# A change to a kernel

A Trainium2 kernel in raw Bass. Each change is traced through the code before it is run; then its result is given, and at the end why.

## The inputs

From the reference program:

~~~python
D_MODEL = 1024
BATCH = 1
SEQ = 512
DEPTH = 2
DEC_BATCH = 1
DEC_SEQ = 32
PAST_LEN = 512
CHUNK = 64
EPS = 1e-6
N_AB = (DEPTH + 1) // 2
N_C = DEPTH // 2
H_A = D_MODEL // 256
DK_A = 128
DV_A = 128
CONV_W = 4
A_QK = H_A * DK_A
A_V = H_A * DV_A
CONV_DIM = 2 * A_QK + A_V
H_B = D_MODEL // 256
HD_B = 128
B_W = H_B * HD_B
FOX_QBLK = 128
HQ_C = D_MODEL // 64
HKV_C = HQ_C // 4
G_C = HQ_C // HKV_C
HD_C = 64
WINDOW = 128
NB_C = WINDOW // CHUNK
H_X = 4
HD_X = 128
MEM_LEN = 256
D_FF = 4 * D_MODEL
AB_IN = CONV_DIM + A_V + 2 * H_A + 3 * B_W + H_B
AB_MIX = A_V + B_W
C_IN = (HQ_C + 2 * HKV_C) * HD_C
C_MIX = HQ_C * HD_C
kernel_name = 'hybrid_stream_gdn_fox_swa_step'
~~~

The reference program's inputs, by name, type and shape:

~~~text
x_prompt: float32 [1, 512, 1024]
mem_prompt: float32 [1, 256, 1024]
x_sample: float32 [1, 32, 1024]
state_gdn: float32 [1, 1, 4, 128, 128]
state_gdn_conv: float32 [1, 1, 3, 1536]
cache_fox_k: float32 [1, 1, 512, 4, 128]
cache_fox_v: float32 [1, 1, 512, 4, 128]
cache_fox_logf: float32 [1, 1, 512, 4]
cache_swa_k: float32 [1, 1, 128, 4, 64]
cache_swa_v: float32 [1, 1, 128, 4, 64]
cache_mem_k: float32 [2, 1, 256, 4, 128]
cache_mem_v: float32 [2, 1, 256, 4, 128]
g_mix: float32 [2, 1024]
w_in_ab: float32 [1, 1024, 3596]
conv_w_a: float32 [1, 4, 1536]
a_log_a: float32 [1, 4]
dt_bias_a: float32 [1, 4]
onorm_g_a: float32 [1, 128]
f_bias_b: float32 [1, 4]
w_out_ab: float32 [1, 1024, 1024]
w_in_c: float32 [1, 1024, 1536]
sinks_c: float32 [1, 16]
w_out_c: float32 [1, 1024, 1024]
g_mem: float32 [2, 1024]
w_xkv: float32 [2, 1024, 1024]
g_cross: float32 [2, 1024]
w_xq: float32 [2, 1024, 512]
w_xo: float32 [2, 512, 1024]
g_mlp: float32 [2, 1024]
w_up: float32 [2, 1024, 4096]
w_down: float32 [2, 4096, 1024]
g_final: float32 [1024]
~~~

## The kernel

This version passes the check below. Parts that the changes do not touch are left out, as marked.

~~~python
import concourse.bass as bass
from concourse import mybir
from contextlib import ExitStack
def build_program(nc, t):
    f32, f32r = mybir.dt.float32, mybir.dt.float32r
    ALU, ACT, AX = mybir.AluOpType, mybir.ActivationFunctionType, mybir.AxisListType
    D = t["x_prompt"].shape[2]
    NPT = t["x_prompt"].shape[1]
    NS = t["x_sample"].shape[1]
    N = NPT + NS
    HALF = N // 2
    KT = D // 128
    H = t["state_gdn"].shape[2]
    HD = 128
# ... lines 15 to 22 left out
    MEM = t["mem_prompt"].shape[1]
    DFF = t["w_up"].shape[2]
    NB = DFF // D
    TT = NPT // 128
# ... lines 27 to 29 left out
    TOK = [(j, 128 * j, 128) for j in range(TT)] + [(TT, NPT, NS)]
    UPAD = PAD + NPT + PAD + NS
    GATES = 3 * H
    LIN = {}
    order = [("in_a", 8, 2), ("in_b", 6, 2)]
# ... lines 35 to 40 left out
    DRAINED = {}
    for name, panels, tpp in order:
        LIN[name] = (p, q, panels, tpp)
        DRAINED[name] = d
        p, q, d = p + panels, q + panels * tpp, d + panels * tpp // (2 if name[:3] == "mlp" else 1)
    PANELS = p
    def last_tile(name):
# ... lines 48 to 53 stand in the diff
    STORES_TOTAL = 2 + 2 * NTOK + 2 + 2 + 4 + 4 + NTOK
    ctx = ExitStack()
    with ctx:
        def sem(name):
            return ctx.enter_context(nc.semaphore(name))
        cursor = [(nc.sbuf_base + 31) // 32 * 32]
        def place(name, shape, dt=f32, at=None):
            size = 4
            for n in shape[1:]:
                size *= n
            size = (size + 31) // 32 * 32
            if at is None:
                at = cursor[0]
                cursor[0] += size
            return nc.alloc_sbuf_tensor_at(name, shape, dt, offset=at)
        x = place("x", [128, KT, N])
        xh_at = cursor[0]
        xh = place("xh", [128, KT, N], f32r)
        xl_at = cursor[0]
        xl = place("xl", [128, KT, N], f32r)
        stage = [place(f"stage{s}", [128, 2048]) for s in range(2)]
        wh = [place(f"wh{s}", [128, 2048], f32r) for s in range(2)]
        wl = [place(f"wl{s}", [128, 2048], f32r) for s in range(2)]
        rstd = place("rstd", [128, N])
        acc_at = cursor[0]
        acc = place("acc", [128, N])
        sq_at = cursor[0]
        sq = place("sq", [128, 2, N])
        probs = place("probs", [128, 3, N], at=acc_at)
        ident = place("ident", [128, 128])
        ones = place("ones", [128, 128])
# ... lines 85 to 98 left out
        eps_col = place("eps_col", [128, 1])
# ... lines 100 to 105 left out
        mem_ss = place("mem_ss", [128, 2])
        mem_rs = place("mem_rs", [128, 2])
        ARENA = cursor[0]
        peak = [ARENA]
        def arena(*parts):
            out, at = [], ARENA
            for part in parts:
                name, shape = part[0], part[1]
                dt = part[2] if len(part) > 2 else f32
                out.append(place(name, shape, dt, at=at))
                size = 4
                for n in shape[1:]:
                    size *= n
                at += (size + 31) // 32 * 32
            peak[0] = max(peak[0], at)
            return out
# ... lines 122 to 129 left out
        size = 4 * KT * GATES
# ... lines 131 to 137 left out
        at = ARENA + 4 * (NCONV * UPAD + H * N)
        at = (at + 31) // 32 * 32
        ka_at = at
# ... lines 141 to 147 left out
        def more(name, shape, dt=f32):
# ... lines 149 to 154 left out
        G = more("G", [128, NTOK, GATES])
# ... lines 156 to 158 left out
        peak[0] = max(peak[0], after_gates[0])
        gat = [ka_at]
        def gbuf(name, shape):
            b = place(name, shape, f32, at=gat[0])
            size = 4
# ... lines 164 to 172 left out
        S = gbuf("S", [128, 3, H, 128])
# ... lines 174 to 189 stand in the diff
        y_rows, yT = arena(("y_rows", [128, NTOK, D]), ("yT", [128, KT, N]))
        assert peak[0] <= nc.sbuf_usable_end, (peak[0], nc.sbuf_usable_end)
        LP = ctx.enter_context(nc.psum_tensor("LP", [128, 4, 512], f32))
        MP = ctx.enter_context(nc.psum_tensor("MP", [128, 4, 512], f32))
        def column(row):
            return cols[:, row:row + 1]
        def gain(norm, k):
            return column(norm * KT + k)
# ... lines 198 to 203 left out
        product_done = sem("product_done")
        drained = sem("drained")
        x_loaded, par_loaded, mask_done = sem("x_loaded"), sem("par_loaded"), sem("mask_done")
        param_turned, param_ready = sem("param_turned"), sem("param_ready")
        x_turned, x_done = sem("x_turned"), sem("x_done")
        sq_ready, sq_used, xh_ready, xs_ready = sem("sq_ready"), sem("sq_used"), sem("xh_ready"), sem("xs_ready")
        stat_done, rstd_ready = sem("stat_done"), sem("rstd_ready")
        act_step, dve_step, pe_step = sem("act_step"), sem("dve_step"), sem("pe_step")
        stored = sem("stored")
        relu_ready, hh_ready, hsq_ready, h_ready, down_mul = (sem("relu_ready"), sem("hh_ready"),
                                                              sem("hsq_ready"), sem("h_ready"), sem("down_mul"))
# ... lines 215 to 218 left out
        tr_ready, pt_ready, o_ready, oh_ready, ol_ready = (sem("tr_ready"), sem("pt_ready"), sem("o_ready"),
                                                           sem("oh_ready"), sem("ol_ready"))
# ... lines 221 to 224 left out
        mem_loaded, mem_act, mem_dve, mem_pe = sem("mem_loaded"), sem("mem_act"), sem("mem_dve"), sem("mem_pe")
# ... lines 226 to 228 left out
        arena_free = sem("arena_free")
        rows_pe, rows_act = sem("rows_pe"), sem("rows_act")
        head_sq, head_sum, head_ln, head_exp, head_mul = (sem("head_sq"), sem("head_sum"), sem("head_ln"),
                                                          sem("head_exp"), sem("head_mul"))
# ... lines 233 to 235 left out
        s_zero, low_done = sem("s_zero"), sem("low_done")
# ... lines 237 to 327 left out
        STORES = [0]
        block = ctx.enter_context(nc.Block())
# ... lines 330 to 342 left out
        def _(sp):
# ... lines 344 to 366 left out
            def first_pair(name, kt=KT):
                src = loads_of(name)
                load(0, src(0), kt, LIN[name][0])
                load(1, src(1), kt, LIN[name][0] + 1)
            def rest(name, kt=KT):
                p0, _, panels, _ = LIN[name]
                src = loads_of(name)
                if panels > 2:
                    with sp.Fori(1, panels // 2) as i:
                        load(0, src(2 * i), kt, p0 + 2 * i)
                        load(1, src(2 * i + 1), kt, p0 + 2 * i + 1)
            def product(name, kt=KT):
                first_pair(name, kt)
                rest(name, kt)
            def mlp(l):
                p0 = LIN[f"mlp{l}"][0]
                up_v = t["w_up"][l].rearrange("(k p) n -> p k n", p=128)
                dn_v = t["w_down"][l].rearrange("(k p) n -> p k n", p=128)
                with sp.Fori(0, NB) as b:
                    for i in range(4):
# ... lines 387 to 402 stand in the diff
                mlp(l)
            first_pair("in_a")
            sp.wait_ge(x_done, KT)
            w = t["w_in_ab"][0].rearrange("(k p) n -> p k n", p=128)
            sp.dma_start(w_gate[:, :, 0:2 * H], w[:, :, 16 * 128:16 * 128 + 2 * H]).then_inc(gate_in, 16)
# ... lines 408 to 411 left out
            p0 = LIN["in_b"][0]
# ... lines 413 to 415 left out
            first_pair("out0")
            sp.wait_ge(product_done, LIN["out0"][1])
# ... lines 418 to 429 stand in the diff
        def _(pool):
            n = [0]
            def step(inst):
                inst.then_inc(mask_done, 1)
                n[0] += 1
                pool.wait_ge(mask_done, n[0])
# ... lines 436 to 465 left out
            for n_, s in enumerate(LEVELS):
                part = level[:, n_, :].rearrange("p (b r c) -> p b r c", r=2, c=s)[:, :, 1, :]
# ... lines 468 to 471 left out
            with pool.Fori(0, PANELS // 2) as i:
                for s in range(2):
                    pool.wait_ge(w_hi, 2 * i + s + 1)
                    pool.tensor_tensor(wl[s][:, :], stage[s][:, :], wh[s][:, :].bitcast(f32), ALU.subtract
# ... lines 476 to 510 stand in the diff
                    with pe.Fori(1, panels // 2) as i:
                        one_pair(name, i, X, None, kt, halves)
            def product(name, X, ready, kt=KT, halves=TOKENS, after_first=None):
                one_pair(name, 0, X, ready, kt, halves, after_first)
                rest(name, X, kt, halves)
            def stat(n):
                def go():
                    pe.wait_ge(sq_used, KT * (n + 1))
                    if n:
                        pe.wait_ge(rstd_ready, n)
                    for half, (a, b) in enumerate(TOKENS):
                        mm = pe.matmul(MP[:, half, 0:HALF], ones[:, :], acc[:, a:b], start=True, stop=True)
                    mm.then_inc(stat_done, 1)
                return go
            XS = (xh, xl)
            def attention(name, also=lambda i: None):
                u0, count = GROUP[name]
                def scores(u):
                    U = UNITS[u]
# ... lines 530 to 581 left out
            for k in range(KT):
                if k >= 2:
                    pe.wait_ge(x_done, k - 1)
                for j, a, P in TOK:
                    mm = pe.transpose(LP[:, 2 * (k % 2) + j // TT, (a % NPT):(a % NPT) + P],
                                      x_rows[0:P, j, 128 * k:128 * k + 128], ident[0:P, 0:P])
# ... lines 588 to 594 stand in the diff
            for k in range(KT):
                for n_, (w, X) in enumerate(((wgh, xh), (wgh, xl), (wgl, xh))):
# ... lines 597 to 650 left out
            pe.wait_ge(drained, last_tile("in_b"))
# ... lines 652 to 745 left out
            def recurrence(name, j):
# ... lines 747 to 772 left out
                else:
                    if j and c == 0:
                        pe.wait_ge(rec_act, j)
                    for h in range(H):
                        o = MP[:, 2, P * h + c * C:P * h + c * C + C]
                        pe.matmul(o, S[:, old, h, :], qe[:, par, h, r], start=True, stop=False, skip_group_check=True)
                        mm = pe.matmul(o, vnew[r, h, :], AT[r, par, h, r], start=False, stop=True,
                                       skip_group_check=True)
                mm.then_inc(rec_pe, 1)
            for j in range(NTOK + 1):
                for what in delta_order(j):
# ... lines 784 to 786 left out
                        recurrence(what[1], j - 1)
# ... lines 788 to 819 stand in the diff
                        mm = pe.transpose(LP[:, h // 2, 256 * (h % 2) + 128 * c:256 * (h % 2) + 128 * c + 128],
# ... lines 821 to 828 stand in the diff
                mlp(l)
            def mlp_block(l, b, after_first):
                P_ = LIN[f"mlp{l}"][0] + 8 * b
                relus, downs = KT * NB * l + KT * b, DRAINED[f"mlp{l}"] + KT * b
                def free(k):
                    if k < 2:
                        return drained, downs - 1 + k
# ... lines 836 to 851 stand in the diff
                mm = pe.transpose(LP[:, 0, 128 * c:128 * c + 128], kc_rows[:, 128 * c:128 * c + 128], ident[:, :])
# ... lines 853 to 876 left out
        def _(act):
            n = [0]
            def step(inst):
                inst.then_inc(act_step, 1)
                n[0] += 1
            def settled():
                act.wait_ge(act_step, n[0])
# ... lines 884 to 886 left out
            def split(s, need):
                act.wait_ge(w_loaded[s], need)
                act.copy(wh[s][:, :], stage[s][:, :]).then_inc(w_hi, 1)
            def splits(p0, t0, tpp, i):
# ... lines 891 to 909 stand in the diff
                dst = rstd[:, :].rearrange("p (a n) -> p a n", a=2)
                step(act.activation(dst, src, ACT.Ln, bias=eps_col[:, :], scale=1.0 / D))
                settled()
                if squared:
                    act.activation(rstd[:, :], rstd[:, :], ACT.Exp, scale=-1.0).then_inc(rstd_ready, 1)
                else:
                    act.activation(rstd[:, :], rstd[:, :], ACT.Exp, scale=-0.5).then_inc(rstd_ready, 1)
            def attention(name, also=lambda i: None):
                u0, count = GROUP[name]
                def exps(u):
                    U = UNITS[u]
# ... lines 921 to 943 left out
                def high(u):
                    U = UNITS[u]
# ... lines 946 to 955 left out
            act.preload_act_table_set("natural_log_exp_and_others")
# ... lines 957 to 963 stand in the diff
            act.wait_ge(gate_in, 16 * 3)
# ... lines 965 to 975 left out
            act.activation(Gb[:, :, 0:H], Gb[:, :, 0:H], ACT.Exp, scale=-1.0).then_inc(gate_act, 1)
# ... lines 977 to 979 left out
# ... lines 980 to 990 stand in the diff
                        act.wait_ge(turn_pe, j + 1)
                        act.copy(row, MP[0:P, j % 4, :]).then_inc(turn_act, 1)
                    for j, a, P in TOK:
                        row = k_out[:, j, :] if j < TT else k_out_s[:, :]
                        act.wait_ge(turn_act, j + 1)
                        dst = t["o_p_fox_k"][0, 0, a:a + P] if j < TT else t["o_s_fox_k"][0, 0]
# ... lines 997 to 1038 left out
                        act.wait_ge(drained, last_tile("in_b"))
# ... lines 1040 to 1116 left out
            store(t["o_p_gdn_state"][0, 0].rearrange("h k v -> k h v"), S[:, 0, :, :])
# ... lines 1118 to 1123 stand in the diff
                if 1 <= h <= H:
                    head_rstd(2 * H + h - 1, 1.0 / HD)
                if h >= 2:
# ... lines 1127 to 1148 stand in the diff
                settled()
                for i, o in ((0, "o_p_mem_k"), (1, "o_p_mem_v")):
                    store(t[o][l, 0].rearrange("(c p) h d -> p c (h d)", p=128), kv_n[:, :, 512 * i:512 * i + 512])
# ... lines 1152 to 1165 stand in the diff
                    for m in range(2):
                        k = 2 * i + m
                        T = t0 + 16 * b + k
                        hcount = KT * NB * l + KT * b + k
                        act.wait_ge(product_done, T + 1)
                        if not (isinstance(hcount, int) and hcount < 2):
                            act.wait_ge(hsq_ready, hcount - 1)
                            act.wait_ge(hh_ready, hcount - 1)
                        act.activation(rel[:, k % 2, :].rearrange("p (a n) -> p a n", a=2),
                                       LP[:, 2 * (k % 2):2 * (k % 2) + 2, 0:HALF], ACT.Relu).then_inc(relu_ready, 1)
                        act.wait_ge(relu_ready, hcount + 1)
# ... lines 1177 to 1197 stand in the diff
            act.copy(kcT[:, :, :].rearrange("p c n -> p (c n)"), LP[:, 0, 0:256]).then_inc(cc_act, 1)
            for j, a, P in TOK:
# ... lines 1200 to 1203 left out
                if j >= TT - 1:
                    act.wait_ge(cc_act, 1 + j + 1)
                    for nm_, src in (("k", kc_out[0:P, j % 2, :]), ("v", v_cn[0:P, j, :])):
                        dst = t[f"o_{'p' if j < TT else 's'}_swa_{nm_}"][0, 0]
# ... lines 1208 to 1214 stand in the diff
                act.copy(y_rows[0:P, j, :].rearrange("p (b n) -> p b n", b=2), LP[0:P, 2 * (j % 2):2 * (j % 2) + 2, :]
# ... lines 1216 to 1220 left out
        def _(dve):
            n = [0]
            def step(inst):
                inst.then_inc(dve_step, 1)
                n[0] += 1
                return n[0]
            def after(count):
# ... lines 1228 to 1262 stand in the diff
                    U = UNITS[u]
# ... lines 1264 to 1274 left out
                        dve.tensor_scalar(nm[0:P, s, :], nm[0:P, s, :], U["scale"], None, ALU.mult
                                          ).then_inc(nm_ready, 1)
# ... lines 1277 to 1341 left out
            for k in range(KT):
                dve.wait_ge(x_turned, k + 1)
                dve.tensor_copy(x[:, k, 0:NPT], LP[:, 2 * (k % 2), 0:NPT])
                dve.tensor_copy(x[:, k, NPT:N], LP[:, 2 * (k % 2) + 1, 0:NS]).then_inc(x_done, 1)
            dve.wait_ge(param_turned, 1)
            dve.wait_ge(param_ready, 1)
            dve.wait_ge(x_turned, KT)
# ... lines 1349 to 1355 stand in the diff
            dve.wait_ge(rstd_ready, 1)
            ta = LIN["in_a"][1]
            def four_conv_rows(i):
                for m in range(4):
                    dve.wait_ge(product_done, ta + 4 * i + m + 1)
# ... lines 1361 to 1512 left out
            for h in range(H + 1):
                if h < H:
                    f = 2 * H + h
                    dve.wait_ge(head_exp, f + 1)
                    dve.scalar_tensor_tensor(out=o_a[:, h, :], in0=o_a[:, h, :], scalar=column(ONORM),
                                             in1=(rstd, acc)[f % 2][:, :], op0=ALU.mult, op1=ALU.mult
                                             ).then_inc(head_mul, 1)
                    dve.wait_ge(head_mul, f + 1)
                    dve.tensor_tensor(o_a[:, h, :], o_a[:, h, :], z[:, h, :], ALU.mult).then_inc(head_y, 1)
                if h:
                    dve.wait_ge(head_hi, h)
# ... lines 1524 to 1556 stand in the diff
                    dve.wait_ge(relu_ready, hcount + 1)
                    if not (isinstance(hcount, int) and hcount < 2):
                        dve.wait_ge(h_ready, hcount - 1)
                    dve.tensor_tensor(hsq[:, k % 2, :], rel[:, k % 2, :], rel[:, k % 2, :], ALU.mult
                                      ).then_inc(hsq_ready, 1)
                    dve.wait_ge(hsq_ready, hcount + 1)
                    dve.wait_ge(hh_ready, hcount + 1)
                    dve.tensor_tensor(hl[:, k, :], hsq[:, k % 2, :], hh[:, k, :].bitcast(f32), ALU.subtract
                                      ).then_inc(h_ready, 1)
                base = NORM_BASE[3 * l + 2]
                for k in range(KT):
                    dve.wait_ge(product_done, t0 + 16 * b + KT + k + 1)
                    count = KT * NB * l + KT * b + k
                    if not (isinstance(count, int) and count < 2):
                        dve.wait_ge(x_done, base + KT + KT * b + k - 1)
                    dve.tensor_tensor(two(dtmp[:, k % 2, :]), banks(k), two(rstd[:, :]), ALU.mult
# ... lines 1573 to 1585 stand in the diff
                dve.wait_ge(product_done, tc + m + 1)
                if m >= 8:
                    dst = (k_c, v_c)[(m - 8) // 2][:, m % 2, :]
                    dve.tensor_tensor(two(dst), banks(m), two(rstd[:, :]), ALU.mult).then_inc(drained, 1)
# ... lines 1590 to 1592 left out
                for h in (2 * m, 2 * m + 1):
                    slot, ho = (h // 8) * 4 + h % 4, (h % 2) * 64
                    inst = dve.scalar_tensor_tensor(
                        out=two(q_c[o:o + 64, slot, :]), in0=LP[ho:ho + 64, 2 * (m % 2):2 * (m % 2) + 2, 0:HALF],
                        scalar=HDC ** -0.5, in1=two(rstd[ho:ho + 64, :]), op0=ALU.mult, op1=ALU.mult)
# ... lines 1598 to 1604 stand in the diff
                                         op0=ALU.mult, op1=ALU.mult).then_inc(y_dve, 1)
# ... lines 1606 to 1617 left out
    _, np_, d = s["x_prompt"]
    ns = s["x_sample"][1]
    _, _, h, dk, dv = s["state_gdn"]
    cw, cdim = s["state_gdn_conv"][2:]
    win, hkv, hdc = s["cache_swa_k"][2:]
    depth, _, mem, hx, hdx = s["cache_mem_k"]
# ... lines 1624 to 1631 left out
    for name, shape in outs:
# ... lines 1633 to 1636 left out
~~~

## The check

Each version is built for the chip and then run in the instruction-level simulator with its race detector on. The run must end, and the outputs must be finite and agree with the reference within bounds. A version can fail by a data race, a semaphore race, a deadlock, NaN or inf, wrong values, a read of memory that it has not written, or a refusal by the build. The simulator fills memory that was never written with NaN and refuses most reads of bytes that still belong to an earlier tile.

## Change 1, to the kernel above

~~~diff
--- before.py
+++ after.py
@@ -48,6 +48,7 @@
         return DRAINED[name] + LIN[name][2] * LIN[name][3]
     PER_LAYER = (2 + NB) * KT
     NORM_BASE = [0, KT, 2 * KT, PER_LAYER, PER_LAYER + KT, PER_LAYER + 2 * KT, 2 * PER_LAYER]
+    LATE_FIRST = [4, 5, 6, 7, 0, 1, 2, 3]
     RES = {"out0": 1, "xo0": 2, "out1": 4, "xo1": 5}
     MASKS = 15 + 6 + 3 + 6 + 6 + 2 + 6 + 2
     GATE_LOGF = 6
@@ -174,16 +175,27 @@
         gsm = gbuf("gsm", [128, 2, 16])
         eg = gbuf("eg", [128, 2, 2, H])
         assert gat[0] <= gates_start
+        mem_at = [ka_at + 4 * H * N]
+        def membuf(name, shape, dt=f32):
+            b = place(name, shape, dt, at=mem_at[0])
+            size = 4
+            for n in shape[1:]:
+                size *= n
+            mem_at[0] += (size + 31) // 32 * 32
+            return b
+        m_rows = membuf("m_rows", [128, 2, D])
+        m_squares = place("m_squares", [128, D], at=mem_at[0])
+        mh, ml = membuf("mh", [128, KT, MEM], f32r), membuf("ml", [128, KT, MEM], f32r)
+        kx_rows, vx_rows = membuf("kx_rows", [128, 2, H * HD]), membuf("vx_rows", [128, 2, H * HD])
+        peak[0] = max(peak[0], mem_at[0])
         (q_c, k_c, v_c, v_cn, kc_out, kc_rows, vc_rows, kcT, PTC) = arena(
             ("q_c", [128, 8, N]), ("k_c", [128, 2, N]), ("v_c", [128, 2, N]),
             ("v_cn", [128, NTOK, HKV * HDC]), ("kc_out", [128, 2, HKV * HDC]),
             ("kc_rows", [128, HKV * HDC]), ("vc_rows", [128, HKV * HDC]), ("kcT", [128, 2, WIN]),
             ("PTC", [128, 2, 5 * 128]))
-        (m_rows, mh, ml, kvT, kv_n, q_x, kx_rows, vx_rows, kxT, PTX) = arena(
-            ("m_rows", [128, 2, D]), ("mh", [128, KT, MEM], f32r), ("ml", [128, KT, MEM], f32r),
+        (kvT, kv_n, q_x, kxT, PTX) = arena(
             ("kvT", [128, KT, MEM]), ("kv_n", [128, 2, D]), ("q_x", [128, H, N]),
-            ("kx_rows", [128, 2, H * HD]), ("vx_rows", [128, 2, H * HD]), ("kxT", [128, H, MEM]),
-            ("PTX", [128, 2, 5 * 128]))
+            ("kxT", [128, H, MEM]), ("PTX", [128, 2, 5 * 128]))
         hh, hl, rel, hsq, dtmp, rstd2 = arena(
             ("hh", [128, KT, N], f32r), ("hl", [128, KT, N], f32r), ("rel", [128, 2, N]),
             ("hsq", [128, 2, N]), ("dtmp", [128, 2, N]), ("rstd2", [128, N]))
@@ -387,16 +399,16 @@
                         load(i % 2, up_v[:, :, bass.ds(b * D + 256 * i, 256)], KT, p0 + 8 * b + i)
                     for i in range(4):
                         load(i % 2, dn_v[:, bass.ds(b * KT, KT), 256 * i:256 * i + 256], KT, p0 + 8 * b + 4 + i)
-            def layer_end(l):
-                rest(f"out{l}")
-                first_pair(f"mem{l}")
-                sp.wait_ge(arena_free, 1 + l)
+            def memory_loads(l):
                 sp.dma_start(m_rows[:, :, :], t["mem_prompt"][0].rearrange("(c p) d -> p c d", p=128)
                              ).then_inc(mem_loaded, 16)
                 sp.dma_start(kx_rows[:, :, :], t["cache_mem_k"][l, 0].rearrange("(c p) h d -> p c (h d)", p=128)
                              ).then_inc(cx_loaded, 16)
                 sp.dma_start(vx_rows[:, :, :], t["cache_mem_v"][l, 0].rearrange("(c p) h d -> p c (h d)", p=128)
                              ).then_inc(cx_loaded, 16)
+            def layer_end(l):
+                rest(f"out{l}")
+                first_pair(f"mem{l}")
                 rest(f"mem{l}")
                 product(f"xq{l}")
                 product(f"xo{l}", 4)
@@ -418,12 +430,15 @@
             for dst, src_, signal in ((kp_rows, "cache_fox_k", kpast_in), (vp_n, "cache_fox_v", vpast_in)):
                 sp.dma_start(dst[:, :, :], t[src_][0, 0].rearrange("(c p) h d -> p c (h d)", p=128)
                              ).then_inc(signal, 16)
+            sp.wait_ge(arena_free, 1)
+            memory_loads(0)
             layer_end(0)
             product("in_c")
             first_pair("out1")
             sp.wait_ge(drained, DRAINED["in_c"] + 4)
             sp.dma_start(kc_rows[:, :], t["cache_swa_k"][0, 0].rearrange("p h d -> p (h d)")).then_inc(cc_loaded, 16)
             sp.dma_start(vc_rows[:, :], t["cache_swa_v"][0, 0].rearrange("p h d -> p (h d)")).then_inc(cc_loaded, 16)
+            memory_loads(1)
             layer_end(1)
             sp.wait_ge(stored, 16 * STORES_TOTAL)
         @block.gpsimd
@@ -476,35 +491,46 @@
                                        ).then_inc(w_lo, 1)
         @block.tensor
         def _(pe):
-            def tile(slot, s, col, W, kt, halves, X, ready=None):
-                w_view = [w[s][:, :].rearrange("p (k n) -> p k n", k=kt) for w in (wh, wl)]
-                mm = None
-                for k in range(kt):
-                    if ready is not None:
-                        pe.wait_ge(ready[0], ready[1] + k + 1)
-                    for n_, (w, part) in enumerate(((0, 0), (0, 1), (1, 0))):
-                        for half, (a, b) in enumerate(halves):
-                            mm = pe.matmul(LP[:, 2 * slot + half, 0:b - a], w_view[w][:, k, col:col + 128],
-                                           X[part][:, k, a:b], start=(k == 0 and n_ == 0),
-                                           stop=(k == kt - 1 and n_ == 2))
-                return mm
             TOKENS = ((0, HALF), (HALF, N))
-            def pair(free, Pn, tpp, kt, halves, X, ready, after_first=None):
+            def block(slot, s, col, k, first, last, kt, halves, X):
+                for n_, (w, part) in enumerate(((wh, 0), (wh, 1), (wl, 0))):
+                    weights = w[s][:, :].rearrange("p (k n) -> p k n", k=kt)[:, k, col:col + 128]
+                    for half, (a, b) in enumerate(halves):
+                        mm = pe.matmul(LP[:, 2 * slot + half, 0:b - a], weights, X[part][:, k, a:b],
+                                       start=(first and n_ == 0), stop=(last and n_ == 2), skip_group_check=True)
+                if last:
+                    mm.then_inc(product_done, 1)
+            def pair(free, Pn, tpp, kt, halves, X, ready, after_first=None, order=None):
+                order, LAG = order or list(range(kt)), 3
+                def wait_free(tt_):
+                    if free(tt_) is not None:
+                        pe.wait_ge(*free(tt_))
                 for s in range(2):
                     pe.wait_ge(w_lo, Pn + s + 1)
-                    for i in range(tpp):
+                    if s == 0 and ready is not None:
+                        wait_free(0)
+                        for i in range(kt + LAG):
+                            if i < kt:
+                                ready(i)
+                                block(0, s, 0, order[i], i == 0, i == kt - 1, kt, halves, X)
+                            if i == kt and after_first is not None:
+                                after_first()
+                            if i == LAG:
+                                wait_free(1)
+                            if i >= LAG:
+                                block(1, s, 128, order[i - LAG], i == LAG, i == kt + LAG - 1, kt, halves, X)
+                    for i in range(2 if s == 0 and ready is not None else 0, tpp):
                         tt_ = s * tpp + i
-                        if free(tt_) is not None:
-                            pe.wait_ge(*free(tt_))
-                        tile(tt_ % 2, s, 128 * i, None, kt, halves, X, ready if tt_ == 0 else None
-                             ).then_inc(product_done, 1)
-                        if tt_ == 0 and after_first is not None:
-                            after_first()
-            def one_pair(name, i, X, ready=None, kt=KT, halves=TOKENS, after_first=None):
+                        wait_free(tt_)
+                        for k in range(kt):
+                            block(tt_ % 2, s, 128 * i, k, k == 0, k == kt - 1, kt, halves, X)
+            def reads(signal, base):
+                return lambda i: pe.wait_ge(signal, base + i + 1)
+            def one_pair(name, i, X, ready=None, kt=KT, halves=TOKENS, after_first=None, order=None):
                 p0, _, _, tpp = LIN[name]
                 d0 = DRAINED[name] + 2 * tpp * i
                 pair(lambda n_: (drained, d0 + n_ - 1) if not isinstance(d0, int) or d0 + n_ >= 2 else None,
-                     p0 + 2 * i, tpp, kt, halves, X, ready, after_first)
+                     p0 + 2 * i, tpp, kt, halves, X, ready, after_first, order)
             def rest(name, X, kt=KT, halves=TOKENS):
                 panels = LIN[name][2]
                 if panels > 2:
@@ -588,7 +614,7 @@
                 mm.then_inc(x_turned, 1)
             pe.wait_ge(x_done, KT)
             pe.wait_ge(param_ready, 2)
-            one_pair("in_a", 0, XS, (xs_ready, 0), after_first=stat(0))
+            one_pair("in_a", 0, XS, reads(xs_ready, 0), after_first=stat(0))
             pe.wait_ge(gate_act, 1)
             pe.wait_ge(gate_dve, 1)
             pe.wait_ge(rstd_ready, 1)
@@ -788,32 +814,41 @@
                     else:
                         inverse(*what, j)
             pe.wait_ge(rec_act, NTOK)
-            for f in range(2 * H, 3 * H):
-                pe.wait_ge(head_sq, f + 1)
-                if f >= 2 * H + 2:
-                    pe.wait_ge(head_mul, f - 1)
-                for half, (a, b) in enumerate(TOKENS):
-                    mm = pe.matmul(MP[:, 2 * (f % 2) + half, 0:HALF], ones[:, :], sq[:, f % 2, a:b],
-                                   start=True, stop=True)
-                mm.then_inc(head_sum, 1)
-            pe.wait_ge(low_done, H)
+            def out0_reads(i):
+                if i == H:
+                    for f in range(2 * H, 3 * H):
+                        pe.wait_ge(head_sq, f + 1)
+                        if f >= 2 * H + 2:
+                            pe.wait_ge(head_mul, f - 1)
+                        for half, (a, b) in enumerate(TOKENS):
+                            mm = pe.matmul(MP[:, 2 * (f % 2) + half, 0:HALF], ones[:, :], sq[:, f % 2, a:b],
+                                           start=True, stop=True)
+                        mm.then_inc(head_sum, 1)
+                if i >= H:
+                    pe.wait_ge(low_done, i - H + 1)
             def layer_end(l):
-                product(f"out{l}", XS, None)
+                if l == 0:
+                    one_pair("out0", 0, XS, out0_reads, order=LATE_FIRST)
+                    pe.wait_ge(head_ln, 3 * H)
+                else:
+                    one_pair("out1", 0, XS)
+                pe.wait_ge(mem_dve, (KT + 1) * l + 1)
                 for k in range(KT):
-                    pe.wait_ge(mem_dve, (KT + 1) * l + 1)
-                    if k >= 2:
-                        pe.wait_ge(mem_dve, (KT + 1) * l + k)
                     for c in range(MEM // 128):
-                        mm = pe.transpose(MP[:, k % 2, 128 * c:128 * c + 128], m_rows[:, c, 128 * k:128 * k + 128],
-                                          ident[:, :])
-                    mm.then_inc(mem_pe, 1)
-                product(f"mem{l}", (mh, ml), (mem_dve, (KT + 1) * l + 1), halves=((0, MEM),))
-                pe.wait_ge(drained, last_tile(f"mem{l}"))
+                        at = MEM * (k // 4) + 128 * c
+                        mm = pe.transpose(MP[:, k % 4, at:at + 128], m_rows[:, c, 128 * k:128 * k + 128], ident[:, :])
+                mm.then_inc(mem_pe, 1)
+                rest(f"out{l}", XS)
+                pe.wait_ge(mem_dve, (KT + 1) * (l + 1))
+                product(f"mem{l}", (mh, ml), None, halves=((0, MEM),))
+                product(f"xq{l}", XS, reads(xs_ready, KT * (3 * l + 1)), after_first=stat(3 * l + 1))
+                pe.wait_ge(rstd_ready, 3 * l + 2)
                 for c in range(MEM // 128):
                     for k in range(KT):
                         mm = pe.transpose(MP[:, 2 * c + k // 4, 128 * (k % 4):128 * (k % 4) + 128],
                                           kvT[:, k, 128 * c:128 * c + 128], ident[:, :])
                 mm.then_inc(cx_pe, 1)
+                pe.wait_ge(drained, last_tile(f"xq{l}"))
                 pe.wait_ge(cx_loaded, 32 * (l + 1))
                 for h in range(H):
                     for c in range(MEM // 128):
@@ -821,8 +856,6 @@
                                           kx_rows[:, c, 128 * h:128 * h + 128], ident[:, :])
                 mm.then_inc(cx_pe, 1)
                 pe.wait_ge(cx_act, 2 * (l + 1))
-                product(f"xq{l}", XS, (xs_ready, KT * (3 * l + 1)), after_first=stat(3 * l + 1))
-                pe.wait_ge(drained, last_tile(f"xq{l}"))
                 attention(f"cross{l}")
                 pe.wait_ge(ol_ready, sum(GROUP[f"cross{l}"]))
                 product(f"xo{l}", XS, None, kt=4)
@@ -836,16 +869,17 @@
                     if k < KT + 2:
                         return relu_ready, relus + k - 1
                     return drained, downs + k - KT - 1
-                pair(free, P_, 2, KT, TOKENS, XS, (xs_ready, KT * (3 * l + 2)) if after_first else None, after_first)
+                pair(free, P_, 2, KT, TOKENS, XS, reads(xs_ready, KT * (3 * l + 2)) if after_first else None,
+                     after_first, LATE_FIRST)
                 pair(lambda n_: free(4 + n_), P_ + 2, 2, KT, TOKENS, XS, None)
-                pair(lambda n_: free(8 + n_), P_ + 4, 2, KT, TOKENS, (hh, hl), (h_ready, relus))
+                pair(lambda n_: free(8 + n_), P_ + 4, 2, KT, TOKENS, (hh, hl), reads(h_ready, relus))
                 pair(lambda n_: free(12 + n_), P_ + 6, 2, KT, TOKENS, (hh, hl), None)
             def mlp(l):
                 mlp_block(l, 0, stat(3 * l + 2))
                 with pe.Fori(1, NB) as b:
                     mlp_block(l, b, None)
             layer_end(0)
-            product("in_c", XS, (xs_ready, KT * 3), after_first=stat(3))
+            product("in_c", XS, reads(xs_ready, KT * 3), after_first=stat(3))
             pe.wait_ge(drained, last_tile("in_c"))
             pe.wait_ge(cc_loaded, 32)
             for c in range(2):
@@ -891,19 +925,23 @@
                 for s in range(2):
                     act.wait_ge(product_done, t0 + 2 * tpp * i + tpp * (s + 1))
                     split(s, 16 * (p0 // 2 + 2) + 16 * i)
+            def split_after(name, T):
+                p0, t0, _, tpp = LIN[name]
+                P_ = p0 + T // tpp
+                act.wait_ge(product_done, t0 + T + 1)
+                split(P_ % 2, 16 * (P_ // 2 + 2))
             def product(name):
                 p0, t0, panels, tpp = LIN[name]
                 with act.Fori(0, panels // 2) as i:
                     splits(p0, t0, tpp, i)
-            def norm(n_, last=False):
-                g = n_
-                for k in range(KT):
-                    act.wait_ge(x_done, NORM_BASE[n_] + k + 1)
-                    if k >= 2:
-                        act.wait_ge(sq_used, KT * n_ + k - 1)
-                    act.activation(sq[:, k % 2, :], x[:, k, :], ACT.Square).then_inc(sq_ready, 1)
-                    if not last:
-                        act.activation(xh[:, k, :], x[:, k, :], ACT.Copy, scale=gain(g, k)).then_inc(xh_ready, 1)
+            def square(n_, k):
+                act.wait_ge(x_done, NORM_BASE[n_] + k + 1)
+                if k >= 2:
+                    act.wait_ge(sq_used, KT * n_ + k - 1)
+                act.activation(sq[:, k % 2, :], x[:, k, :], ACT.Square).then_inc(sq_ready, 1)
+            def high_part(n_, k):
+                act.wait_ge(x_done, NORM_BASE[n_] + k + 1)
+                act.activation(xh[:, k, :], x[:, k, :], ACT.Copy, scale=gain(n_, k)).then_inc(xh_ready, 1)
             def make_rstd(n_, squared=False):
                 act.wait_ge(stat_done, n_ + 1)
                 src = MP[:, 0:2, 0:HALF]
@@ -957,7 +995,9 @@
             act.wait_ge(param_turned, 1)
             act.copy(cols[:, :], MP[:, 0, 0:NROW]).then_inc(param_ready, 1)
             act.wait_ge(param_ready, 1)
-            norm(0)
+            for k in range(KT):
+                square(0, k)
+                high_part(0, k)
             split(0, 16)
             split(1, 16)
             make_rstd(0)
@@ -980,11 +1020,9 @@
             act.wait_ge(conv_dve, 2)
             act.preload_act_table_set("silu_and_others")
             act.activation(z[:, :, :], z[:, :, :], ACT.Silu).then_inc(conv_act, 2)
-            p0, t0, _, _ = LIN["in_b"]
             for T in range(NCONV):
                 if T % 2:
-                    act.wait_ge(product_done, t0 + T + 1)
-                    split(T // 2 % 2, 16 * ((p0 + T // 2) // 2 + 2))
+                    split_after("in_b", T)
                 if T == 7:
                     for j, a, P in TOK:
                         row = k_out[:, j, :] if j < TT else k_out_s[:, :]
@@ -1118,6 +1156,7 @@
             store(t["o_s_gdn_state"][0, 0].rearrange("h k v -> k h v"), S[:, 1, :, :])
             act.wait_ge(rec_act, NTOK)
             act.wait_ge(stored, 16 * STORES[0])
+            act.nop().then_inc(arena_free, 1)
             for h in range(H + 2):
                 if h < H:
                     head_square(2 * H + h, o_a[:, h, :])
@@ -1127,22 +1166,33 @@
                     act.wait_ge(head_y, h - 1)
                     act.copy(xh[:, h - 2, :], o_a[:, h - 2, :]).then_inc(head_hi, 1)
             def layer_end(l):
-                product(f"out{l}")
                 act.wait_ge(stored, 16 * STORES[0])
-                act.nop().then_inc(arena_free, 1)
-                act.wait_ge(mem_loaded, 16 * (l + 1))
-                for c in range(MEM // 128):
-                    step(act.activation(kv_n[:, c, :], m_rows[:, c, :], ACT.Square, accum_out=mem_ss[:, c:c + 1]))
-                settled()
-                step(act.activation(mem_rs[:, :], mem_ss[:, :], ACT.Ln, bias=eps_col[:, :], scale=1.0 / D))
-                settled()
-                act.activation(mem_rs[:, :], mem_rs[:, :], ACT.Exp, scale=-0.5).then_inc(mem_act, 1)
-                for k in range(KT):
-                    act.wait_ge(mem_pe, KT * l + k + 1)
-                    act.activation(mh[:, k, :], MP[:, k % 2, 0:MEM], ACT.Copy, scale=gain(7 + l, k)
-                                   ).then_inc(mem_act, 1)
-                norm(3 * l + 1)
-                product(f"mem{l}")
+                for T in range(KT):
+                    if T % 2:
+                        split_after(f"out{l}", T)
+                    square(3 * l + 1, T)
+                    if T == 1:
+                        act.wait_ge(mem_loaded, 16 * (l + 1))
+                        for c in range(MEM // 128):
+                            step(act.activation(m_squares[:, :], m_rows[:, c, :], ACT.Square,
+                                                accum_out=mem_ss[:, c:c + 1]))
+                            settled()
+                        step(act.activation(mem_rs[:, :], mem_ss[:, :], ACT.Ln, bias=eps_col[:, :], scale=1.0 / D))
+                        settled()
+                        act.activation(mem_rs[:, :], mem_rs[:, :], ACT.Exp, scale=-0.5).then_inc(mem_act, 1)
+                    for k in range(2 * (T - 4), 2 * (T - 3)) if T >= 4 else ():
+                        act.wait_ge(mem_pe, l + 1)
+                        if k >= 4:
+                            act.wait_ge(mem_dve, (KT + 1) * l + k - 2)
+                        at = MEM * (k // 4)
+                        act.activation(mh[:, k, :], MP[:, k % 4, at:at + MEM], ACT.Copy, scale=gain(7 + l, k)
+                                       ).then_inc(mem_act, 1)
+                for T in range(KT):
+                    if T % 2:
+                        split_after(f"mem{l}", T)
+                    high_part(3 * l + 1, T)
+                make_rstd(3 * l + 1)
+                product(f"xq{l}")
                 act.wait_ge(cx_pe, 2 * l + 1)
                 for c in range(MEM // 128):
                     step(act.copy(kv_n[:, c, :].rearrange("p (b n) -> p b n", b=2), MP[:, 2 * c:2 * c + 2, :]))
@@ -1152,14 +1202,17 @@
                 act.nop().then_inc(cx_act, 1)
                 act.wait_ge(cx_pe, 2 * l + 2)
                 act.copy(kxT[:, :, :].rearrange("p (b h) n -> p b (h n)", b=2), LP[:, 0:2, :]).then_inc(cx_act, 1)
-                rstd_then_product(3 * l + 1, f"xq{l}")
                 attention(f"cross{l}")
-                product(f"xo{l}")
-                norm(3 * l + 2)
+                for T in range(KT):
+                    if T == 3:
+                        split_after(f"xo{l}", T)
+                    square(3 * l + 2, T)
+                    if T >= KT - 4:
+                        high_part(3 * l + 2, T)
+                for k in range(4):
+                    high_part(3 * l + 2, k)
+                split_after(f"xo{l}", KT - 1)
                 mlp(l)
-            def rstd_then_product(n_, name):
-                make_rstd(n_)
-                product(name)
             def mlp_block(l, b, last):
                 p0, t0, _, _ = LIN[f"mlp{l}"]
                 for i in range(4):
@@ -1177,21 +1230,30 @@
                         act.activation(hh[:, k, :], rel[:, k % 2, :], ACT.Square).then_inc(hh_ready, 1)
                     split(i % 2, 16 * ((p0 + i) // 2 + 2) + 64 * b)
                 for i in range(4):
+                    if last:
+                        square(3 * l + 3, 2 * i)
+                        next_input(l, 2 * i)
+                    if last and i == 3:
+                        square(3 * l + 3, 2 * i + 1)
+                        next_input(l, 2 * i + 1)
                     act.wait_ge(product_done, t0 + 16 * b + 8 + 2 * (i + 1))
-                    if not (last and i >= 2):
+                    if not (last and l == 1 and i >= 2):
                         split(i % 2, 16 * ((p0 + 4 + i) // 2 + 2) + 64 * b)
+                    if last and i < 3:
+                        square(3 * l + 3, 2 * i + 1)
+                        next_input(l, 2 * i + 1)
+            def next_input(l, k):
+                if l == 0:
+                    high_part(3, k)
             def mlp(l):
                 act.wait_ge(stored, 16 * STORES[0])
                 p0, t0, _, _ = LIN[f"mlp{l}"]
                 make_rstd(3 * l + 2, squared=True)
                 mlp_block(l, 0, False)
-                end = NB if l == 0 else NB - 1
-                with act.Fori(1, end) as b:
+                with act.Fori(1, NB - 1) as b:
                     mlp_block(l, b, False)
-                if l == 1:
-                    mlp_block(l, NB - 1, True)
+                mlp_block(l, NB - 1, True)
             layer_end(0)
-            norm(3)
             make_rstd(3)
             product("in_c")
             act.wait_ge(cc_pe, 1)
@@ -1208,7 +1270,6 @@
                         store(dst.rearrange("p h d -> p (h d)"), src)
             attention("swa")
             layer_end(1)
-            norm(6, last=True)
             make_rstd(6)
             for j, a, P in TOK:
                 act.wait_ge(y_pe, j + 1)
@@ -1228,35 +1289,29 @@
                 dve.wait_ge(dve_step, count)
             def settled():
                 after(n[0])
-            def norm(n_, last=False):
-                g = n_
-                for k in range(KT):
-                    if not last:
-                        dve.wait_ge(xh_ready, KT * n_ + k + 1)
-                        dve.wait_ge(x_done, NORM_BASE[n_] + k + 1)
-                        dve.scalar_tensor_tensor(out=xl[:, k, :], in0=x[:, k, :], scalar=gain(g, k),
-                                                 in1=xh[:, k, :].bitcast(f32), op0=ALU.mult, op1=ALU.subtract
-                                                 ).then_inc(xs_ready, 1)
-                    dve.wait_ge(sq_ready, KT * n_ + k + 1)
-                    if k:
-                        dve.wait_ge(sq_used, KT * n_ + k)
-                        dve.tensor_tensor(acc[:, :], acc[:, :], sq[:, k % 2, :], ALU.add).then_inc(sq_used, 1)
-                    else:
-                        dve.tensor_copy(acc[:, :], sq[:, 0, :]).then_inc(sq_used, 1)
+            def accumulate(n_, k):
+                dve.wait_ge(sq_ready, KT * n_ + k + 1)
+                if k:
+                    dve.wait_ge(sq_used, KT * n_ + k)
+                    dve.tensor_tensor(acc[:, :], acc[:, :], sq[:, k % 2, :], ALU.add).then_inc(sq_used, 1)
+                else:
+                    dve.tensor_copy(acc[:, :], sq[:, 0, :]).then_inc(sq_used, 1)
+            def low_part(n_, i, k):
+                dve.wait_ge(xh_ready, KT * n_ + i + 1)
+                dve.scalar_tensor_tensor(out=xl[:, k, :], in0=x[:, k, :], scalar=gain(n_, k),
+                                         in1=xh[:, k, :].bitcast(f32), op0=ALU.mult, op1=ALU.subtract
+                                         ).then_inc(xs_ready, 1)
             def banks(T):
                 s = T % 2
                 return LP[:, 2 * s:2 * s + 2, 0:HALF]
             def two(v):
                 return v.rearrange("p (a n) -> p a n", a=2)
-            def residual_product(name):
-                _, t0, panels, tpp = LIN[name]
-                with dve.Fori(0, KT // 4) as i:
-                    for m in range(4):
-                        dve.wait_ge(product_done, t0 + 4 * i + m + 1)
-                        dst = x[:, bass.ds(4 * i + m, 1), :].rearrange("p o (a n) -> p (o a) n", a=2)
-                        dve.tensor_tensor(dst, banks(m), dst, ALU.add).then_inc(x_done, 1)
-                        dve.wait_ge(x_done, NORM_BASE[RES[name]] + 4 * i + m + 1)
-                        dve.nop().then_inc(drained, 1)
+            def residual_tile(name, k):
+                t0 = LIN[name][1]
+                dve.wait_ge(product_done, t0 + k + 1)
+                dve.tensor_tensor(two(x[:, k, :]), banks(k), two(x[:, k, :]), ALU.add).then_inc(x_done, 1)
+                dve.wait_ge(x_done, NORM_BASE[RES[name]] + k + 1)
+                dve.nop().then_inc(drained, 1)
             def attention(name, also=lambda i: None):
                 u0, count = GROUP[name]
                 def scored(u):
@@ -1349,7 +1404,9 @@
             step(dve.memset(ua[:, :, 0:PAD], 0.0))
             dve.tensor_copy(ua[:, :, PAD + NPT:PAD + NPT + PAD].rearrange("p f i -> p i f"),
                             MP[:, 1, 0:PAD * NCONV].rearrange("p (i f) -> p i f", i=PAD)).then_inc(param_ready, 1)
-            norm(0)
+            for k in range(KT):
+                low_part(0, k, k)
+                accumulate(0, k)
             dve.wait_ge(gate_act, 1)
             dve.tensor_tensor(wgl[:, :, :], w_gate[:, :, :], wgh[:, :, :].bitcast(f32), ALU.subtract
                               ).then_inc(gate_dve, 1)
@@ -1524,33 +1581,46 @@
                     dve.tensor_tensor(xl[:, h - 1, :], o_a[:, h - 1, :], xh[:, h - 1, :].bitcast(f32), ALU.subtract
                                       ).then_inc(low_done, 1)
             def layer_end(l):
-                residual_product(f"out{l}")
-                dve.wait_ge(mem_act, (KT + 1) * l + 1)
-                for c in range(MEM // 128):
-                    inst = dve.tensor_scalar(m_rows[:, c, :], m_rows[:, c, :], mem_rs[:, c:c + 1], None, ALU.mult)
-                inst.then_inc(mem_dve, 1)
-                for k in range(KT):
-                    dve.wait_ge(mem_act, (KT + 1) * l + k + 2)
-                    dve.scalar_tensor_tensor(out=ml[:, k, :], in0=MP[:, k % 2, 0:MEM], scalar=gain(7 + l, k),
-                                             in1=mh[:, k, :].bitcast(f32), op0=ALU.mult, op1=ALU.subtract
-                                             ).then_inc(mem_dve, 1)
-                norm(3 * l + 1)
-                _, t0, panels, tpp = LIN[f"mem{l}"]
-                with dve.Fori(0, KT // 4) as i:
-                    for m in range(4):
-                        dve.wait_ge(product_done, t0 + 4 * i + m + 1)
-                        dve.tensor_copy(kvT[:, bass.ds(4 * i + m, 1), :].rearrange("p o n -> p (o n)"),
-                                        LP[:, 2 * (m % 2), 0:MEM]).then_inc(drained, 1)
+                for T in range(KT):
+                    residual_tile(f"out{l}", T)
+                    if T:
+                        accumulate(3 * l + 1, T - 1)
+                    if T == 2:
+                        dve.wait_ge(mem_act, (KT + 1) * l + 1)
+                        for c in range(MEM // 128):
+                            inst = dve.tensor_scalar(m_rows[:, c, :], m_rows[:, c, :], mem_rs[:, c:c + 1], None,
+                                                     ALU.mult)
+                        inst.then_inc(mem_dve, 1)
+                    for k in range(2 * (T - 4), 2 * (T - 3)) if T >= 4 else ():
+                        dve.wait_ge(mem_act, (KT + 1) * l + k + 2)
+                        at = MEM * (k // 4)
+                        dve.scalar_tensor_tensor(out=ml[:, k, :], in0=MP[:, k % 4, at:at + MEM],
+                                                 scalar=gain(7 + l, k), in1=mh[:, k, :].bitcast(f32),
+                                                 op0=ALU.mult, op1=ALU.subtract).then_inc(mem_dve, 1)
+                accumulate(3 * l + 1, KT - 1)
+                t0 = LIN[f"mem{l}"][1]
+                for T in range(KT):
+                    dve.wait_ge(product_done, t0 + T + 1)
+                    dve.tensor_copy(kvT[:, T, :], LP[:, 2 * (T % 2), 0:MEM]).then_inc(drained, 1)
+                    low_part(3 * l + 1, T, T)
                 dve.wait_ge(rstd_ready, 3 * l + 2)
                 t0 = LIN[f"xq{l}"][1]
                 for m in range(H):
                     dve.wait_ge(product_done, t0 + m + 1)
                     dve.tensor_tensor(two(q_x[:, m, :]), banks(m), two(rstd[:, :]), ALU.mult).then_inc(drained, 1)
                 attention(f"cross{l}")
-                residual_product(f"xo{l}")
-                norm(3 * l + 2)
+                for T in range(KT):
+                    residual_tile(f"xo{l}", T)
+                    if T:
+                        accumulate(3 * l + 2, T - 1)
+                    if T > KT - 4:
+                        low_part(3 * l + 2, T - 5, T - 1)
+                low_part(3 * l + 2, 3, KT - 1)
+                accumulate(3 * l + 2, KT - 1)
+                for k in range(4):
+                    low_part(3 * l + 2, 4 + k, k)
                 mlp(l)
-            def mlp_block(l, b):
+            def mlp_block(l, b, last=False):
                 t0, d0 = LIN[f"mlp{l}"][1], DRAINED[f"mlp{l}"]
                 for k in range(KT):
                     hcount = KT * NB * l + KT * b + k
@@ -1573,13 +1643,21 @@
                                       ).then_inc(drained, 1)
                     dve.wait_ge(drained, d0 + KT * b + k + 1)
                     dve.tensor_tensor(x[:, k, :], x[:, k, :], dtmp[:, k % 2, :], ALU.add).then_inc(x_done, 1)
+                    if last and k:
+                        next_norm(l, k - 1)
+                if last:
+                    next_norm(l, KT - 1)
+            def next_norm(l, k):
+                if l == 0:
+                    low_part(3, k, k)
+                accumulate(3 * l + 3, k)
             def mlp(l):
                 dve.wait_ge(rstd_ready, 3 * l + 3)
                 mlp_block(l, 0)
-                with dve.Fori(1, NB) as b:
+                with dve.Fori(1, NB - 1) as b:
                     mlp_block(l, b)
+                mlp_block(l, NB - 1, True)
             layer_end(0)
-            norm(3)
             dve.wait_ge(rstd_ready, 4)
             tc = LIN["in_c"][1]
             for m in range(12):
@@ -1598,7 +1676,6 @@
                 inst.then_inc(drained, 1)
             attention("swa")
             layer_end(1)
-            norm(6, last=True)
             dve.wait_ge(rstd_ready, 7)
             for k in range(KT):
                 dve.scalar_tensor_tensor(out=yT[:, k, :], in0=x[:, k, :], scalar=gain(6, k), in1=rstd[:, :],
~~~

### Trace

1. The hunks in order.
 - `LATE_FIRST` is added.
 - `membuf` moves `m_rows, mh, ml, kx_rows, vx_rows` to `ka_at + 4*H*N`; `m_squares` aliases `mh`; the cross arena shrinks.
 - SP: `memory_loads(l)` moves ahead of `layer_end`; `arena_free` is waited once.
 - PE: `tile` becomes `block`; `pair` interleaves tiles 0 and 1 with LAG 3 and an order; `stat` is issued at `i == kt`.
 - PE: `out0_reads` puts the head sums inside out0; `layer_end` is reordered, with MP transposes in one batch and `mem_pe` once per layer.
 - ACT: `split_after`, `square`, `high_part`; `layer_end` and the last MLP block carry the next norm.
 - DVE: `accumulate`, `low_part`, `residual_tile`, `next_norm`.

2. Sizes: N=544, HALF=272, KT=8, H=4, MEM=256, NB=4. UPAD is 550; with 12 conv tiles `ka_at` is ARENA + 4*(6600+2176) = ARENA+35104, so membuf starts at +43808 and ends 32768 bytes later at +76576. The cross arena is 8192+8192+8704+4096+5120 = 34304, below membuf. The swa arena sums to 41472 and `y_rows, yT` to 37888, both below 43808. The MLP arena reaches 50048: `dtmp` (43520 to 47872) and `rstd2` overlap `m_rows` only.

3. Can `memory_loads(1)` hit a live `dtmp`? SP first waits `drained, DRAINED["in_c"] + 4`. The in_c drains follow DVE's last `x_done` add through `xs_ready` and `product_done`, so `dtmp` is dead. In layer 1, `dtmp` is written again only after cross attention, when `m_rows` is finished. Layer 0's `kx_rows` and `vx_rows` reads ended before xo0.

4. Can `memory_loads(0)` hit live GDN data? ACT increments `arena_free` after `rec_act, NTOK` and after all stores. Still live are `o_a` and `z`. The conv area and one H*N buffer lie below `ka_at`, and the load skips one more H*N buffer. The placement lines are left out; the printed skip fits but does not prove it.

5. `m_squares` and `mh` share bytes. ACT writes squares with `settled()` after each, then writes `mh` from T=4. Layer 1's squares come after every layer 0 read of `mh`. Closed.

6. `pair` with `ready`: tile 0 goes to LP banks 0,1 and tile 1 to banks 2,3, so each accumulation group has its own banks. As the Trainium skill's PSUM page states, a start clears bits only in its own bank, so interleaving is harmless. Trip i=0: `ready(0)`, then `order[0]` for tile 0. Trip i=3: `wait_free(1)`, tile 1 starts on `order[0]`. Trip i=7 ends tile 0; i=8 runs `stat`; i=10 ends tile 1. `product_done` rises in tile order.

7. out0: for i=0..3, order gives k=4..7 with no wait on `low_done`. Are `xh/xl[4..7]` written? The head loop writes only 0..3; the upper half belongs to fox attention, before `rec_act, NTOK`. The exact fox `ol_ready` wait is in left-out lines. LP's last GDN readers are likewise left out. At i=4 the four head sums run, then `low_done, 1..4` match k=0..3. Head sums need only ACT and DVE head steps, which need nothing later from PE, so no cycle forms.

8. MP in out: `head_ln, 3*H` frees the head sums and `mem_dve, 9l+1` the scaled rows. Transposes put k in bank k%4 at column 256*(k//4), 512 columns in all. ACT at T=4 waits `mem_pe, l+1` and copies k=0,1. For k=4 in bank 0 it waits `mem_dve, 9l+2`, which is `ml[0]` done; k=7 waits 9l+5, `ml[3]`. DVE reads a bank only after that k's `mem_act`, so ACT and DVE never share one. PE waits `mem_dve, 9(l+1)` before using MP again.

9. Deadlock in out: tiles 0..3 use the first two panels. ACT at T=1 splits panel 2 after `product_done t0+2`, squares tile 1, then waits the rows, whose load precedes `rest("out0")`. DVE at T=2 needs `mem_act, 9l+1`; ACT gives it without anything from DVE after tile 1. T=3's split gives panel 3. `square(3)` needs `sq_used` 8n+2, DVE's accumulate 1, done at T=2. No cycle.

10. mem and xq: `high_part(0)` follows `square(7)`, hence all out products, so PE no longer reads the old `xh`. Splits at T=5,7 feed xq. The removed `last_tile("mem")` wait looks dangerous for `kvT`: tile 1 of xq waits `drained, d0`, meaning every mem drain, before the transposes. `rstd_ready, 3l+2` protects MP banks 0,1 from the pending Ln. The kx transposes into LP wait the last xq drain.

11. xo and MLP: xo has kt=4 and reads `xh[0..3]`, so `high_part` at T=4..7 writes unused rows 4..7; rows 0..3 wait for x_done of tile 7. DVE's pairs are T=5:(0,4), T=6:(1,5), T=7:(2,6), then (3,7), then (4..7, 0..3). This matches both ACT's order and `LATE_FIRST`. `split_after` at T=3 and T=7 maps to panels 0 and 1 with tpp=4.

12. `probs` overlays `acc` and `sq`. `square(n,0)` waits a residual tile, which follows PE's `ol_ready` wait in cross. Closed for xo; for out0 the head `sq` reads precede tile 0's end.

13. Last MLP block: x_done 49..56 equals NORM_BASE[3]+k+1. i=0 takes squares 0,1 around the split of panel 6; i=1 takes 2,3 and panel 7; i=2 takes 4,5; i=3 takes 6,7 before the last split. Tile 6 needs panel 7, split at i=1. `square(3)` needs accumulate 1, issued after DVE's k=2. `xh[0]` is overwritten after a down tile, so all up reads are over. For l=1 the last two splits are skipped, since no weights follow.

14. Counts: `xh_ready` and `xs_ready` rise 8 for each of norms 0..5, `sq_used` 8 for norms 0..6, `cx_loaded` 32 and `mem_loaded` 16 per layer. `drained` and `x_done` totals are unchanged. The dropped `x_done` wait in `low_part` is covered through `xh_ready`.

15. Forecast: every printed chain closes. The riskiest access is PE's early read of `xh/xl[4..7]` and early LP write in out0, held by `pe.wait_ge(rec_act, NTOK)` with the earlier fox phase partly unseen; next is the layer 0 load into membuf, held by `arena_free`. Passing is the likelier result; a data race at one of these is the alternative.

Verdict before the run: it passes the check (chance of passing: 75 in 100).

### Result

The version passed the check.

## Why change 1 passed

A near version failed with a data race:

~~~text
RaceCondition: Single-core race (core 0)
WRITE(PTX_149) without proper synchronization with prior op READ(v_cn_139) that updates stored to 320, but this WRITE only waited on stored >= 288. The prior op is SDMA packets on HWDGE queue of Activation (qActDynamicHW) engines 0,1,2,3,4,5,6,7,8,9,10,11,12,13,14,15 (#20 on engine 0).
Prior Instruction I-11128 : ACT DMACopy out=[dt.float32@o_p_swa_v_set:[[256, 128], [1, 256]]] in=[dt.float32@v_cn_139_set+768:[[1280, 128], [1, 256]]] queue=qActDynamicHW mode=Copy oob_is_err=True cce_op=AluOpType.bypass single_packet=False ant_dge_precooked=True  update:S[stored]+=16
[cut]
~~~

From that version to this one:

~~~diff
--- before.py
+++ after.py
@@ -1167,4 +1167,5 @@
                     act.copy(xh[:, h - 2, :], o_a[:, h - 2, :]).then_inc(head_hi, 1)
             def layer_end(l):
+                act.wait_ge(stored, 16 * STORES[0])
                 for T in range(KT):
                     if T % 2:
~~~

The easiest break is the reuse of one arena. The arenas of `v_cn` and `PTX` start from the same base: `v_cn` covers bytes 26112 to 31232, and `PTX`, after this change, 29184 to 34304. ACT stores slices of `v_cn` to DRAM by DMA before `attention("swa")` and `layer_end(1)`, and cross attention in `layer_end(1)` then fills `PTX`.

The line that keeps this right is `act.wait_ge(stored, 16 * STORES[0])` at the head of ACT's `layer_end`. `STORES_TOTAL` is 29. Its first four terms and layer 0's two memory stores give 18, which is 288; the four swa stores bring the count to 22, which is 352.

The near version differs only by lacking that line. Its message names the read of `v_cn` at element offset 768 (bytes 29184 to 30208, the start of `PTX`), completing at 320, the 20th store, against a write that had waited only for 288. Without the line, ACT's last wait was the one in `mlp(0)`, before the swa stores.

The rule comes from the message and from the Trainium skill's DMA page: only a DMA's full semaphore count says it is finished. Issuing a store orders no later compute write of its bytes. Which engine writes `PTX` is in left-out lines. Layer 0 waits on `stored` before the head loop as well.

The trace in hindsight. The forecast was right. The trace never tested the risk that the near version shows: step 2 sums the cross and swa arenas separately ("below membuf") but does not lay `PTX` over `v_cn`, and no step asks which wait covers the swa stores before `layer_end(1)`. Step 15's "every printed chain closes" therefore passed over the `stored` chain, which does close. Its riskiest access lay elsewhere.

Step 7 ("the upper half belongs to fox attention") and step 4 ("the printed skip fits but does not prove it") rested on left-out lines; step 12's cover for the swa attention is also unseen. The pass settles these doubts in the simulator only; on the chip they are not run.

To carry over. When a change moves work or re-packs an arena that overlaps buffers still being stored by DMA, lay the new byte ranges over the old ones and find the wait on the full store count that precedes the first overwrite, for each layer separately.
